# A change to a kernel

A Trainium2 kernel in Tile. Each change is traced through the code before it is run; then its result is given, and at the end why.

## The inputs

From the reference program:

~~~python
D_MODEL = 1024
BATCH = 1
SEQ = 256
DEPTH = 1
HEAD_DIM = 64
SWA_HEADS = 8
SWA_KV_HEADS = 2
SWA_GROUP = SWA_HEADS // SWA_KV_HEADS
WINDOW = 128
DIFF_HEADS = 4
DIFF_VDIM = 2 * HEAD_DIM
BLOCK = 128
D_FF = 2816
CONV_WIDTH = 3
RMS_EPS = 1e-6
NEG_INF = -1e30
SWA_Q = SWA_HEADS * HEAD_DIM
SWA_KV = SWA_KV_HEADS * HEAD_DIM
DIFF_QK = DIFF_HEADS * 2 * HEAD_DIM
DIFF_V = DIFF_HEADS * DIFF_VDIM
IN_COLS = SWA_Q + 2 * SWA_KV + 2 * DIFF_QK + DIFF_V + 2 * D_MODEL
MEM_LEN = 256
CONV_CH = 512
CONV_GROUPS = 8
MOBA_HEADS = 8
MOBA_HEAD_DIM = 64
MOBA_WIDTH = MOBA_HEADS * MOBA_HEAD_DIM
MOBA_BLOCK = 256
MOBA_TOPK = 3
MOBA_QCHUNK = 16
MEM_HEADS = 4
MEM_HEAD_DIM = 128
MEM_WIDTH = MEM_HEADS * MEM_HEAD_DIM
N_BRANCH = 3
IN_SPLITS = [CONV_CH, CONV_CH, CONV_CH, MOBA_WIDTH, MOBA_WIDTH, MOBA_WIDTH, MEM_WIDTH,
             D_MODEL, D_MODEL, D_MODEL]
IN_COLS_2 = sum(IN_SPLITS)
FFN_CONV_WIDTH = 3
EPS = 1e-6
_drawn_inputs = setup_inputs
def setup_inputs(seed=0):
    out = dict(first_inputs(seed))
    for name, value in second_inputs(seed + 1).items():
        if name != "x":
            out[name + "_2"] = value
    return out
def setup_inputs(seed=0):
    import zlib
    import numpy as np
    out = dict(_drawn_inputs(seed))
    spreads = {}
    factors = {'norm1_g': 8.0,
     'swa_sinks': 10.855,
     'diff_lambda': 2.778,
     'diff_subln_g': 8.0,
     'norm2_g': 6.901,
     'conv_b': 8.0,
     'g_mix_2': 3.044,
     'b_gate_2': 8.0,
     'conv_b_2': 24.376,
     'moba_q_gain_2': 32.643,
     'moba_k_gain_2': 31.266,
     'g_mem_2': 8.0,
     'memq_gain_2': 8.0,
     'memk_gain_2': 8.0,
     'g_ffn_2': 15.069,
     'ffn_conv_b_2': 21.249}
    for name, (base, spread) in spreads.items():
        noise = np.random.default_rng([zlib.crc32(name.encode()), seed]).standard_normal(out[name].shape)
        drawn = base * np.exp(spread * noise) if base else spread * noise
        out[name] = __import__('jax').numpy.asarray(drawn.astype(out[name].dtype))
    for name, factor in factors.items():
        out[name] = (out[name] * factor).astype(out[name].dtype)
    return out
~~~

## The kernel

This version passes the check below.

~~~python
from contextlib import ExitStack
import numpy as np
import concourse.bass as bass
import concourse.tile as tile
from concourse import mybir
from concourse._compat import with_exitstack
F32 = mybir.dt.float32
F32R = mybir.dt.float32r
AF = mybir.ActivationFunctionType
ALU = mybir.AluOpType
AX = mybir.AxisListType.X
P = 128
D = 1024
S = 256
NK = D // P
DFF = 2816
NF = DFF // P
EPS = 1e-6
TPU = 8
UNIT = TPU * P
NTILES = 2096
NUNITS = NTILES // TPU
LAM_INIT = 0.2
VEC = [
    ("c", 8), ("b_ada", 48), ("norm1_g", 8), ("norm2_g", 8), ("final_g", 8),
    ("g_mix_2", 8), ("g_mem_2", 8), ("g_ffn_2", 8), ("b_gate_2", 24),
    ("conv_b", 22), ("conv_w", 66), ("conv_b_2", 4), ("conv_w_2", 12),
    ("ffn_conv_b_2", 22), ("ffn_conv_w_2", 66), ("memq_gain_2", 1),
    ("memk_gain_2", 1), ("diff_subln_g", 1), ("moba_q_gain_2", 1), ("moba_k_gain_2", 1),
]
VOFF = {}
NV = 0
for _n, _c in VEC:
    VOFF[_n] = NV
    NV += _c
class Ordered:
    def __init__(self, tc, engine):
        self.tc, self.engine, self.on = tc, engine, False
    def __getattr__(self, name):
        f = getattr(self.engine, name)
        def call(*args, **kw):
            ins = f(*args, **kw)
            if self.on:
                self.tc.keep_in_program_order(ins)
            return ins
        return call
class Weights:
    def __init__(self, act, dve, sp, dram, pool, raw_bufs, part_bufs, ahead, order):
        self.act, self.dve, self.sp, self.dram, self.pool = act, dve, sp, dram, pool
        self.raw_bufs, self.part_bufs, self.ahead = raw_bufs, part_bufs, ahead
        self.order = order
        self.nraw = 0
        self.nhigh = 0
        self.nsplit = 0
        self.raw = {}
        self.parts = {}
        self.pos = 0
        self.side = None
        self.auto = True
    def fetch(self, upto):
        while self.nraw < min(upto, NUNITS):
            t = self.pool.tile([P, UNIT], F32, tag="raw", name=f"raw{self.nraw}", bufs=self.raw_bufs)
            self.sp.dma_start(t, self.dram[self.nraw])
            self.raw[self.nraw] = t
            self.nraw += 1
    def high(self, upto, pieces=1):
        while self.nhigh < min(upto, NUNITS):
            s = self.nhigh
            self.fetch(s + 1)
            self.nhigh += 1
            hi = self.pool.tile([P, UNIT], F32R, tag="whi", name=f"whi{s}", bufs=self.part_bufs)
            lo = self.pool.tile([P, UNIT], F32R, tag="wlo", name=f"wlo{s}", bufs=self.part_bufs)
            self.parts[s] = (hi, lo)
            for c in self.pieces(pieces):
                self.act.activation(hi[:, c], self.raw[s][:, c], AF.Copy)
    def low(self, upto, pieces=1):
        while self.nsplit < min(upto, NUNITS):
            s = self.nsplit
            self.high(s + 1)
            self.nsplit += 1
            src = self.raw.pop(s)
            hi, lo = self.parts[s]
            for c in self.pieces(pieces):
                self.dve.tensor_tensor(lo[:, c], src[:, c], hi[:, c].bitcast(F32), ALU.subtract)
            if self.side is not None:
                next(self.side, None)
            if self.auto:
                self.fetch(s + 1 + self.raw_bufs)
    def split(self, upto, pieces=1):
        for s in range(self.nsplit, min(upto, NUNITS)):
            self.high(s + 1, pieces)
            self.low(s + 1, pieces)
    @staticmethod
    def pieces(n):
        return [slice(i * UNIT // n, (i + 1) * UNIT // n) for i in range(n)]
    def take(self, what, k, c0, n=1):
        for i in range(n):
            self.order.append((what, k, c0 + i * P))
        s, o = divmod(self.pos, TPU)
        assert o + n <= TPU
        self.pos += n
        self.split(s + 1 + self.ahead)
        hi, lo = self.parts[s]
        return hi[:, o * P:(o + n) * P], lo[:, o * P:(o + n) * P]
@with_exitstack
def two_blocks(ctx, tc, order, ada_order, xT, memT, vec, adaw, wst, bias8, ident_d, lam_d, sink_d, out):
    nc = tc.nc
    act, dve, pe, sp = engines = [Ordered(tc, e) for e in (nc.scalar, nc.vector, nc.tensor, nc.sync)]
    cp = ctx.enter_context(tc.tile_pool(name="cp", bufs=1))
    wp = ctx.enter_context(tc.tile_pool(name="wp", bufs=1))
    ap = ctx.enter_context(tc.tile_pool(name="ap", bufs=4))
    rp = ctx.enter_context(tc.tile_pool(name="rp", bufs=2))
    tp = ctx.enter_context(tc.tile_pool(name="tp", bufs=2))
    pp = ctx.enter_context(tc.tile_pool(name="pp", bufs=8, space=bass.MemoryType.PSUM))
    NDEF = 6
    WARM = 12
    T2K = 4
    HN = 6
    PIN1 = False
    HP = 20
    FIRST = 2
    AH = 1, 1, 1, 3, 5
    LEAD, PER, OFFS = 2, 4.0, (0, 4, 7, 10)
    RATES = 0.7, 0.7, 1
    rate = [RATES[0]]
    W = Weights(act, dve, sp, wst, wp, 6, 5, 3, order)
    uid = [0]
    def bank():
        uid[0] += 1
        return pp.tile([P, 512], F32, tag="b", name=f"b{uid[0]}")
    def act8(nm, n=S, dt=F32R):
        return ap.tile([P, NK, 258], dt, tag="act8", name=nm)[:, :, :n]
    def res(nm):
        return rp.tile([P, NK, S], F32, tag="res", name=nm)
    def row(nm):
        return tp.tile([P, S], F32, tag="row", name=nm, bufs=4)
    def tmp(nm, shape, tag, bufs=2, dt=F32):
        uid[0] += 1
        return tp.tile(shape, dt, tag=tag, name=f"{nm}{uid[0]}", bufs=bufs)
    def t1k(nm):
        return tmp(nm, [P, S], "t1k", bufs=6)
    def t2k(nm, shape=(P, 2, S)):
        return tmp(nm, list(shape), "t2k", bufs=T2K)
    def const(nm, n):
        return cp.tile([P, n], F32, name=nm)
    def halves(t):
        return t.rearrange("p (a b) -> p a b", a=2)
    def mm3(o, w, x, first, last):
        pe.matmul(o, w[0], x[0], start=first, stop=False)
        pe.matmul(o, w[0], x[1], start=False, stop=False)
        pe.matmul(o, w[1], x[0], start=False, stop=last)
    def fm_steps(o, what, c, nk, x, per=4):
        for k in range(nk):
            mm3(o, W.take(what, k, c * P), (x[0][:, k], x[1][:, k]), k == 0, k == nk - 1)
            if k % per == per - 1 and k < nk - 1:
                yield
    def fm_chunk(*args):
        for _ in fm_steps(*args):
            pass
    def out_chunks(what, x, then):
        bs = [bank()[:, :S] for _ in range(FIRST)]
        for k in range(NK):
            for c, b in enumerate(bs):
                mm3(b, W.take(what, k, c * P), (x[0][:, k], x[1][:, k]), k == 0, k == NK - 1)
        for c in range(NK):
            if c == NK - 1:
                then()
            if c >= FIRST:
                bs.append(bank()[:, :S])
                fm_chunk(bs[c], what, c, NK, x)
            yield c, bs[c]
    def fm_pairs(chunks, what, k, x):
        for i, (b, c) in enumerate(chunks):
            o = b[:, i % 2 * S:(i % 2 + 1) * S]
            wh, wl = W.take(what, k, c * P)
            skip = i % 2 == 1
            first = pe.matmul(o, wh, x[0], start=k == 0 and not skip, stop=False, skip_group_check=skip)
            if k == 0 and not skip:
                opened = first
            elif k == 0:
                tc.add_manual_dep(first.ins, opened.ins.name,
                                  mybir.DependencyInfo(mybir.DependencyClass.NoSync, mybir.DependencyReason.DATA),
                                  reason="the bank's first product clears it")
            pe.matmul(o, wh, x[1], start=False, stop=False, skip_group_check=skip)
            pe.matmul(o, wl, x[0], start=False, stop=k == NK - 1, skip_group_check=skip)
    def tm_steps(bs, what, c0, x, ks=range(NK), per=2):
        for k in ks:
            wh, wl = W.take(what, k, c0, 4)
            for t in range(2):
                sl = slice(t * P, (t + 1) * P)
                pe.matmul(bs[t], x[0][:, k, sl], wh, start=k == 0, stop=False)
                pe.matmul(bs[t], x[1][:, k, sl], wh, start=False, stop=False)
                pe.matmul(bs[t], x[0][:, k, sl], wl, start=False, stop=k == NK - 1)
            if k % per == per - 1 and k < NK - 1:
                yield
    def tm_product(what, c0, x):
        bs = [bank(), bank()]
        for _ in tm_steps(bs, what, c0, x):
            pass
        return bs
    def split_to(hi, lo, src):
        act.activation(hi, src, AF.Copy)
        dve.tensor_tensor(lo, src, hi.bitcast(F32), ALU.subtract)
    def scaled_split(hi, lo, src, col):
        act.activation(hi, src, AF.Copy, scale=col)
        dve.scalar_tensor_tensor(lo, src, col, hi.bitcast(F32), ALU.mult, ALU.subtract)
    def stt(o, a, s, b, op0, op1):
        dve.scalar_tensor_tensor(o, a, s, b, op0, op1)
    eps = const("eps", 1)
    dve.memset(eps, EPS)
    ones = const("ones", P)
    dve.memset(ones, 1.0)
    warm = const("warm", 1)
    rs = const("rs", 14)
    def table(f, after):
        act.activation(warm, after[:, 0:1], f)
    table(AF.Tanh, eps)
    cold = bank()
    for _ in range(WARM):
        pe.matmul(cold[:, :P], ones, ones, start=True, stop=True)
    mem_sb = res("mem_sb")
    x_sb = res("x_sb")
    vec_sb = const("vec_sb", NV)
    ident = const("ident", P)
    nc.scalar.dma_start(vec_sb, vec)
    nc.scalar.dma_start(ident, ident_d)
    def V(name, k=0, n=1):
        return vec_sb[:, VOFF[name] + k:VOFF[name] + k + n]
    cpool = ctx.enter_context(ExitStack())
    c_all = cpool.enter_context(tc.tile_pool(name="c", bufs=1)).tile([P, D], F32, name="c_all")
    m1 = ctx.enter_context(ExitStack())
    mp = m1.enter_context(tc.tile_pool(name="mix1", bufs=1))
    qa = mp.tile([P, 4, S], F32, name="qa")
    ka = mp.tile([P, S], F32, name="ka")
    va = mp.tile([P, 2, P], F32, name="va")
    qd = mp.tile([P, 4, S], F32, name="qd")
    kd = mp.tile([P, 4, S], F32, name="kd")
    vd = mp.tile([P, 2, 512], F32, name="vd")
    gate = mp.tile([P, 8, 2, S], F32, name="gate")
    bias_sb = mp.tile([P, 20, P], F32, name="bias_sb")
    cs = const("cs", NK)
    mod = const("mod", 48)
    landing = [gate[:, i:i + 2].rearrange("p a b c -> p (a b c)") for i in (0, 2, 4, 6)]
    landing += [t.rearrange("p a b -> p (a b)") for t in (qd, kd, vd, bias_sb[:, 0:8], bias_sb[:, 8:16])]
    NL = len(landing)
    ADA = [f for k in range(NK) for f in (8 + k, k)]
    def ada_block(f, raw):
        dve.tensor_tensor_reduce(raw, raw, c_all, 0.5, V("b_ada", f), ALU.mult, ALU.add, mod[:, f:f + 1])
    def ada_load(queue, to, f):
        queue.dma_start(to, adaw[len(ada_order)])
        ada_order.append(f)
    def load(what):
        for w in what.split():
            if w == "w":
                W.fetch(W.nraw + 1)
            elif w == "a":
                i = len(ada_order)
                ada_load(sp, landing[i % NL], ADA[i])
            else:
                i, to, src = int(w[1]), *((x_sb, xT) if w[0] == "x" else (mem_sb, memT))
                n = 4 if w[0] == "x" else 2
                sp.dma_start(to[:, n * i:n * i + n], src[:, n * i:n * i + n])
    def ada_rest(blocks, buf, queue):
        n = buf.shape[1]
        for i in range(n):
            ada_load(queue, buf[:, i], blocks[i])
        yield
        due = rate[0]
        for i, f in enumerate(blocks):
            while due < 1:
                due += rate[0]
                yield
            due -= 1
            ada_block(f, buf[:, i % n])
            if i + n < len(blocks):
                ada_load(queue, buf[:, i % n], blocks[i + n])
    def add_square(ss, src, k, scale=1.0):
        if k == 0:
            act.activation(ss, src, AF.Square, scale=scale)
        else:
            sq = t1k("sq")
            act.activation(sq, src, AF.Square, scale=scale)
            dve.tensor_tensor(ss, ss, sq, ALU.add)
    def rsqrt_mean(dst, src, n):
        act.activation(dst, src, AF.Sqrt, bias=eps[:, 0:1], scale=1.0 / n)
        dve.reciprocal(dst, dst)
    def token_sums(sums):
        b = bank()
        for i, ss in enumerate(sums):
            for t in range(2):
                pe.matmul(b[:, 2 * i + t:2 * i + t + 1], ss[:, t * P:(t + 1) * P], ones[:, 0:1],
                                 start=True, stop=True)
        return b
    def spread(b, cols):
        for t in range(2):
            pe.matmul(b[:, t * P:(t + 1) * P], cols[:, t:t + 1].to_broadcast((P, P)), ident,
                             start=True, stop=True)
    def rows_rstd(ss, nm, then):
        r, rms, b = row(nm), t1k("rms"), bank()
        pe.matmul(b[:, :S], ones, ss, start=True, stop=True)
        act.activation(rms, b[:, :S], AF.Sqrt, bias=eps[:, 0:1], scale=1.0 / D)
        table(then, rms)
        dve.reciprocal(r, rms)
        return r
    def head_norm(ps, r, nh, dst, gain):
        dh = 512 // nh
        n = [t2k("hn", (P, nh, dh)) for _ in range(2)]
        sq = [x.rearrange("p a b -> p (a b)") for x in n]
        f = tmp("hst", [P, 2, 8], "hst", bufs=1)[:, :, :nh]
        for t in range(2):
            act.activation(sq[t], ps[t], AF.Square, scale=r[:, t:t + 1])
            dve.tensor_reduce(f[:, t], n[t], AX, ALU.add)
        yield
        rsqrt_mean(f, f, dh)
        dve.tensor_tensor(f, f, r.unsqueeze(2).to_broadcast((P, 2, nh)), ALU.mult)
        for t in range(2):
            dve.tensor_tensor(n[t], ps[t].rearrange("p (a b) -> p a b", a=nh),
                              f[:, t].unsqueeze(2).to_broadcast((P, nh, dh)), ALU.mult)
        yield
        for t in range(2):
            b = bank()
            for i in range(4):
                pe.transpose(b[:, i * P:(i + 1) * P], sq[t][:, i * P:(i + 1) * P], ident)
            act.activation(dst[:, :, t * P:(t + 1) * P], b.rearrange("p (a b) -> p a b", a=4), AF.Copy, scale=V(gain))
        yield
    W.auto = False
    W.ahead = 0
    for e in engines:
        e.on = True
    load("m0 w w m1 w w m2 w w")
    mg = act8("mg_hi"), act8("mg_lo")
    kmT = cp.tile([P, 4, S], F32, name="kmT")
    vm = cp.tile([P, 2, 512], F32, name="vm")
    bk, bv = (bank(), bank()), (bank(), bank())
    G1 = const("G1", 8)
    mem_r, r1 = rs[:, 0:2], rs[:, 2:4]
    h = act8("h_hi"), act8("h_lo")
    def mem_operand(ks):
        for k in ks:
            scaled_split(mg[0][:, k], mg[1][:, k], mem_sb[:, k], V("g_mem_2", k))
    def memory_product(bs, c0, ks):
        for _ in tm_steps(bs, "w_mem_kv_2", c0, mg, ks):
            pass
    def sum_squares(src, nm, sums):
        acc = None
        for k in range(0, NK, 2):
            sq = tmp(nm, [P, 2, 384], "s3k", bufs=3)[:, :, :S]
            act.activation(sq, src[:, k:k + 2], AF.Square)
            yield
            if acc is None:
                acc = sq
            else:
                dve.tensor_tensor(acc, acc, sq, ALU.add)
        ss = t1k(nm)
        dve.tensor_tensor(ss, acc[:, 0], acc[:, 1], ALU.add)
        sums.append(ss)
        yield
    def ada_chunk(k):
        ada_block(8 + k, landing[2 * k % NL])
        dve.scalar_tensor_tensor(G1[:, k:k + 1], mod[:, 8 + k:9 + k], 1.0, V("norm1_g", k), ALU.add, ALU.mult)
        ada_block(k, landing[(2 * k + 1) % NL])
    def scaled_rows(ks):
        dve.tensor_tensor(hs[:, ks], x_sb[:, ks], r1.unsqueeze(1).to_broadcast((P, 2, S)), ALU.mult)
    def h_sum(k):
        for t in (h[0][:, k], hs[:, k]):
            act.activation(t, hs[:, k], AF.Identity, scale=G1[:, k:k + 1], bias=mod[:, k:k + 1])
    def h_low(k):
        dve.tensor_tensor(h[1][:, k], hs[:, k], h[0][:, k].bitcast(F32), ALU.subtract)
    mem_operand(range(2))
    act.activation(cs, V("c", 0, 8), AF.Tanh, scale=0.5)
    W.split(1, 2)
    stt(cs, cs, 1.0, V("c", 0, 8), ALU.add, ALU.mult)
    memory_product(bk, 0, range(2))
    W.split(2)
    mem_operand(range(2, 4))
    memory_product(bv, 512, range(2))
    load("m3 x0 x1 w w a a")
    W.split(3)
    memory_product(bk, 0, range(2, 4))
    W.split(4)
    load("w w a a")
    mem_operand(range(4, 6))
    memory_product(bv, 512, range(2, 4))
    W.split(5)
    for i in range(2):
        b = bank()
        for k in range(4):
            pe.matmul(b[:, k * P:(k + 1) * P], cs[:, 4 * i + k:4 * i + k + 1].to_broadcast((P, P)), ident,
                      start=True, stop=True)
        act.activation(c_all[:, i * 512:(i + 1) * 512], b, AF.Copy)
    memory_product(bk, 0, range(4, 6))
    sums = []
    squares = sum_squares(mem_sb, "memsq", sums)
    next(squares)
    W.split(6)
    load("w w a a")
    mem_operand(range(6, 8))
    memory_product(bv, 512, range(4, 6))
    next(squares)
    next(squares)
    W.split(7)
    load("w a a")
    memory_product(bk, 0, range(6, 8))
    table(AF.Sqrt, eps)
    next(squares)
    next(squares)
    hs = res("hs")
    for _ in sum_squares(x_sb, "xsq", sums):
        pass
    W.split(8)
    load("w")
    b = token_sums(sums)
    rsqrt_mean(rs[:, 0:4], b[:, 0:4], D)
    memory_product(bv, 512, range(6, 7))
    b = bank()
    spread(b[:, :S], r1)
    r1 = row("r1")
    act.activation(r1, b[:, :S], AF.Copy)
    scaled_rows(slice(0, 2))
    memory_product(bv, 512, range(7, 8))
    ada_chunk(0)
    W.high(10)
    h_sum(0)
    W.low(9)
    load("w a a")
    h_low(0)
    W.low(10)
    for i in (2, 4, 6):
        scaled_rows(slice(i, i + 2))
    load("w")
    km = kmT.rearrange("p (a b) c -> p a (b c)", a=2)
    for t in range(2):
        act.activation(km[:, t], bk[t], AF.Copy)
    for t in range(2):
        act.activation(vm[:, t], bv[t], AF.Copy, scale=mem_r[:, t:t + 1])
    sinks = const("sinks", 8)
    cols = [6, 7, 8, 9, 10, 11, 12, 13, 4, 5, 0, 1, 2, 3]
    banks = [bank() for _ in range(7)]
    chunks = [(banks[i // 2], c) for i, c in enumerate(cols)]
    def product(k, part=slice(0, 14)):
        fm_pairs(chunks[part], "w_in", k, (h[0][:, k], h[1][:, k]))
    ups = (10, 12, 14, 15, 17, 19, 21, 22)
    loads = ["w a a", "w", "w a a", "w", "w a a"]
    for k in range(NK):
        if k < NK - 1:
            ada_chunk(k + 1)
            W.high(ups[k + 1])
            h_sum(k + 1)
            for u in range(ups[k] + 1, ups[k + 1] + 1):
                W.low(u)
                if loads:
                    load(loads.pop(0))
                else:
                    W.auto = True
                if u == ups[k] + 1:
                    h_low(k + 1)
        else:
            side = ada_rest(list(range(16, 40)), rp.tile([P, 2, D], F32, tag="res", name="ada_buf"), sp)
            next(side)
            W.side = side
        product(k)
    assert W.auto
    sp.dma_start(sinks, sink_d.to_broadcast((P, 8)))
    sp.dma_start(bias_sb, bias8[:, 0:20])
    W.ahead = AH[3]
    for e in engines:
        e.on = False
    for i, dst in enumerate((qd[:, 0:2], qd[:, 2:4], kd[:, 0:2], kd[:, 2:4])):
        act.activation(dst, halves(banks[i]), AF.Copy)
    act.activation(ka, banks[4][:, :S], AF.Copy)
    vaf = t1k("vaf")
    act.activation(vaf, banks[4][:, S:], AF.Copy)
    for i in range(2):
        act.activation(qa[:, 2 * i:2 * i + 2], halves(banks[5 + i]), AF.Copy)
    b = bank()
    for t in range(2):
        pe.transpose(b[:, t * P:(t + 1) * P], vaf[:, t * P:(t + 1) * P], ident)
    act.activation(va, b[:, :S].rearrange("p (a b) -> p a b", a=2), AF.Copy)
    lamb = tmp("lamb", [P, 4, 64], "t1k", bufs=6)
    sp.dma_start(lamb, lam_d.to_broadcast((P, 256)).rearrange("p (a b) -> p a b", a=4))
    lam = const("lam", 4)
    lp = tmp("lp", [P, 2, 64], "t1k", bufs=6)
    dve.tensor_tensor(lp, lamb[:, 0:4:2], lamb[:, 1:4:2], ALU.mult)
    dve.tensor_reduce(lam[:, 0:2], lp, AX, ALU.add)
    act.activation(lam[:, 0:2], lam[:, 0:2], AF.Exp)
    stt(lam[:, 2:3], lam[:, 1:2], -LAM_INIT, lam[:, 0:1], ALU.add, ALU.subtract)
    sub_g = const("sub_g", 1)
    dve.tensor_scalar(sub_g, V("diff_subln_g"), 1.0 - LAM_INIT, None, ALU.mult)
    def bias(off, diag):
        return bias_sb[:, off:diag + 1:diag - off]
    QT = (slice(0, 128), slice(128, 384))
    def causal_scores(q, kk, maps):
        s = tmp("s", [P, 2, 384], "s3k", bufs=3)
        mx = tmp("mx", [P, 16], "mx", bufs=3)
        bs = bank(), bank()
        rows = slice(0, 64), slice(64, 128)
        for b, pr in zip(bs, rows):
            pe.matmul(b[:, 0:128], q[pr, 0:128], kk[pr, 0:128], start=True, stop=True)
        for b, pr in zip(bs, rows):
            pe.matmul(b[:, 128:384], q[pr, 128:256], kk[pr], start=True, stop=True)
        for m in range(2):
            b, bi = bs[m], maps[m][0]
            dve.tensor_tensor_reduce(s[:, m, 0:128], b[:, 0:128], bi[:, 1], 0.125, -3e38,
                                           ALU.add, ALU.max, mx[:, 2 * m:2 * m + 1])
            dve.tensor_tensor_reduce(halves(s[:, m, 128:384]), halves(b[:, 128:384]), bi, 0.125, -3e38,
                                           ALU.add, ALU.max, mx[:, 2 * m + 1:2 * m + 2])
        nm = mx[:, 4:8]
        if maps[0][1] is None:
            dve.tensor_scalar(nm, mx[:, 0:4], -1.0, None, ALU.mult)
        else:
            stt(nm, mx[:, 0:4], -1.0, maps[2], ALU.mult, ALU.min)
        sm = mx[:, 8:12]
        es = None if maps[0][1] is None else mx[:, 12:16]
        for m in range(2):
            for t in range(2):
                i = 2 * m + t
                act.activation(s[:, m, QT[t]], s[:, m, QT[t]], AF.Exp, bias=nm[:, i:i + 1],
                                     accum_out=sm[:, i:i + 1])
            if es is not None:
                act.activation(es[:, 2 * m:2 * m + 2], nm[:, 2 * m:2 * m + 2], AF.Exp, bias=maps[m][1])
        return s, sm, es
    def inverse(sm, es):
        if es is not None:
            dve.tensor_tensor(sm, sm, es, ALU.add)
        dve.reciprocal(sm, sm)
    def turned(p):
        b = bank()
        for i in range(3):
            pe.transpose(b[:, i * P:(i + 1) * P], p[:, i * P:(i + 1) * P], ident)
        pt = tmp("pt", [P, 384], "pt", bufs=4)
        act.activation(pt, b[:, 0:384], AF.Copy)
        return pt
    def pair_attention(q, kk, maps, v, hi, lo):
        p, rs, es = causal_scores(q, kk, maps)
        yield
        inverse(rs, es)
        for m in range(2):
            for t in range(2):
                i = 2 * m + t
                act.activation(p[:, m, QT[t]], p[:, m, QT[t]], AF.Copy, scale=rs[:, i:i + 1])
        yield
        pts = [turned(p[:, m]) for m in range(2)]
        yield
        b = bank()
        o = [b[m * 64:(m + 1) * 64] for m in range(2)]
        for m in range(2):
            pe.matmul(o[m][:, 0:256], v(m, 0), pts[m][:, 0:256], start=True, stop=False)
        for m in range(2):
            pe.matmul(o[m][:, 128:256], v(m, 1), pts[m][:, 256:384], start=False, stop=True)
        act.activation(hi, b[:, :S], AF.Copy)
        dve.tensor_tensor(lo, b[:, :S], hi.bitcast(F32), ALU.subtract)
        yield
    d_out = []
    d_ss = const("d_ss", 8)
    def diff_attention(i):
        p, rs, es = causal_scores(qd[:, i], kd[:, i], [(bias(8 + i, 13 + 2 * i), None)] * 2)
        yield
        inverse(rs, es)
        dve.tensor_scalar(rs[:, 2:4], rs[:, 2:4], lam[:, 2:3], None, ALU.mult)
        for t in range(2):
            act.activation(p[:, 0, QT[t]], p[:, 0, QT[t]], AF.Copy, scale=rs[:, t:t + 1])
            stt(p[:, 0, QT[t]], p[:, 1, QT[t]], rs[:, 2 + t:3 + t], p[:, 0, QT[t]], ALU.mult, ALU.add)
        yield
        pt = turned(p[:, 0])
        yield
        b = bank()
        v = [vd[:, t, i * P:(i + 1) * P] for t in range(2)]
        pe.matmul(b[:, 0:128], pt[:, 0:128], v[0], start=True, stop=True)
        pe.matmul(b[:, 128:256], pt[:, 128:256], v[0], start=True, stop=False)
        pe.matmul(b[:, 128:256], pt[:, 256:384], v[1], start=False, stop=True)
        o = qd[:, i].rearrange("p (a b) -> p a b", a=2)
        act.activation(o, b[:, :S].rearrange("p (a b) -> p a b", a=2), AF.Copy)
        sq = t1k("dsq")
        for t in range(2):
            act.activation(sq[:, t * P:(t + 1) * P], o[:, t], AF.Square, accum_out=d_ss[:, 2 * i + t:2 * i + t + 1])
        d_out.append(o)
        yield
    def diff_norm(hi, lo):
        rsqrt_mean(d_ss, d_ss, P)
        for i in range(4):
            for t in range(2):
                dve.tensor_scalar(d_out[i][:, t], d_out[i][:, t], d_ss[:, 2 * i + t:2 * i + t + 1], None, ALU.mult)
        yield
        for j in range(2):
            b = bank()
            for i in range(2):
                for t in range(2):
                    pe.transpose(b[:, i * S + t * P:i * S + (t + 1) * P], d_out[2 * j + i][:, t], ident)
            scaled_split(hi[:, 2 * j:2 * j + 2], lo[:, 2 * j:2 * j + 2], halves(b), sub_g[:, 0:1])
            yield
    def memory_attention(i, q, hi, lo):
        b = bank()
        for t in range(2):
            pe.matmul(b[:, t * S:(t + 1) * S], q[:, t * P:(t + 1) * P], kmT[:, i], start=True, stop=True)
        sc = P ** -0.5
        mx = tmp("mx", [P, 16], "mx", bufs=3)
        dve.tensor_reduce(mx[:, 0:2], halves(b), AX, ALU.max)
        dve.tensor_scalar(mx[:, 2:4], mx[:, 0:2], -sc, None, ALU.mult)
        p = tmp("pm", [P, 2, S], "s3k", bufs=3)
        for t in range(2):
            act.activation(p[:, t], b[:, t * S:(t + 1) * S], AF.Exp, bias=mx[:, 2 + t:3 + t], scale=sc,
                                 accum_out=mx[:, 4 + t:5 + t])
        yield
        dve.reciprocal(mx[:, 4:6], mx[:, 4:6])
        for t in range(2):
            dve.tensor_scalar(p[:, t], p[:, t], mx[:, 4 + t:5 + t], None, ALU.mult)
        yield
        b = bank()
        for kt in range(2):
            for t in range(2):
                pe.transpose(b[:, kt * S + t * P:kt * S + (t + 1) * P], p[:, t, kt * P:(kt + 1) * P], ident)
        pt = t2k("ptm")
        act.activation(pt, halves(b), AF.Copy)
        yield
        b = bank()
        for kt in range(2):
            pe.matmul(b[:, :S], vm[:, kt, i * P:(i + 1) * P], pt[:, kt], start=kt == 0, stop=kt == 1)
        act.activation(hi, b[:, :S], AF.Copy)
        dve.tensor_tensor(lo, b[:, :S], hi.bitcast(F32), ALU.subtract)
        yield
    def pipeline(units, filler, lead, period, stages):
        done = 0
        for at, i in sorted((lead + period * i + a, i) for i in range(len(units)) for a in stages):
            while done < at:
                next(filler, None)
                done += 1
            with tc.high_priority(offset=HP):
                next(units[i])
        for _ in filler:
            pass
    def rest1():
        bs = [bank(), bank()]
        yield from tm_steps(bs, "w_in", 14 * P, h, per=1)
        for t in range(2):
            act.activation(vd[:, t], bs[t], AF.Copy)
        yield
        for g in range(8):
            b = bank()
            yield from fm_steps(b[:, :S], "w_in", 18 + g, NK, h)
            yield
            yield from fm_steps(b[:, S:], "w_in", 26 + g, NK, h)
            act.activation(gate[:, g], halves(b), AF.Tanh, scale=0.5)
            yield
            if g == HN:
                yield from head_norm((km[:, 0], km[:, 1]), mem_r, 4, kmT, "memk_gain_2")
            if g == 5:
                yield from norm_d
    o = act8("o_hi"), act8("o_lo")
    norm_d = diff_norm(o[0][:, 4:8], o[1][:, 4:8])
    nsink = tmp("nsink", [P, 4, 2, 2], "nsink", bufs=1)
    dve.tensor_scalar(nsink, sinks.rearrange("p (m j) -> p j m", m=2).unsqueeze(3).to_broadcast((P, 4, 2, 2)),
                            -1.0, None, ALU.mult)
    rate[0] = RATES[1]
    units = [diff_attention(j) for j in range(4)]
    for j in range(4):
        units.append(pair_attention(qa[:, j], ka, [(bias(i, 12 + i), sinks[:, i:i + 1]) for i in (j, 4 + j)]
                                    + [nsink[:, j].rearrange("p a b -> p (a b)")],
                                    lambda m, t: va[:, t, m * 64:(m + 1) * 64], o[0][:, j], o[1][:, j]))
    for e in engines:
        e.on = PIN1
    pipeline(units, rest1(), LEAD, PER, OFFS)
    for e in engines:
        e.on = False
    rate[0] = RATES[2]
    g = act8("mg_hi"), act8("mg_lo")
    for c in range(NK):
        b = bank()
        fm_chunk(b[:, S:], "w_branch_diff", c, 4, (o[0][:, 4:], o[1][:, 4:]))
        fm_chunk(b[:, :S], "w_branch_swa", c, 4, o)
        t = gate[:, c]
        stt(t, t, 1.0, halves(b), ALU.add, ALU.mult)
        dve.tensor_tensor(t[:, 0], t[:, 0], t[:, 1], ALU.add)
        split_to(g[0][:, c], g[1][:, c], t[:, 0])
    m1.close()
    m2 = ctx.enter_context(ExitStack())
    fp = m2.enter_context(tc.tile_pool(name="ffn1", bufs=1))
    for _ in W.side:
        pass
    g1h = const("g1h", 8)
    dve.tensor_scalar(g1h, mod[:, 16:24], 0.5, None, ALU.mult)
    G2 = const("G2", 8)
    stt(G2, mod[:, 32:40], 1.0, V("norm2_g", 0, 8), ALU.add, ALU.mult)
    x1 = res("x1")
    y = act8("x1_hi", 258), act8("x1_lo", 258)
    sh = tmp("sh", [P, 8, 2], "sh", bufs=1)
    dve.tensor_copy(sh, mod[:, 24:32].unsqueeze(2).to_broadcast((P, 8, 2)))
    split_to(y[0][:, :, 256:258], y[1][:, :, 256:258], sh)
    ss1 = row("ss1")
    for c, b in out_chunks("w_out", g, lambda: table(AF.Sqrt, ss1)):
        stt(x1[:, c], b, g1h[:, c:c + 1], x_sb[:, c], ALU.mult, ALU.add)
        scaled_split(y[0][:, c, :S], y[1][:, c, :S], x1[:, c], G2[:, c:c + 1])
        add_square(ss1, x1[:, c], c)
    def conv3(o, pad, w, j, n, bias):
        c1, c2 = t1k("c1"), t1k("c2")
        act.activation(c1, pad[:, 2:258], AF.Identity, scale=V(w, 2 * n + j), bias=bias)
        stt(c2, pad[:, 1:257], V(w, n + j), c1, ALU.mult, ALU.add)
        stt(o, pad[:, 0:256], V(w, j), c2, ALU.mult, ALU.add)
    wsum = const("wsum", NF)
    dve.tensor_tensor(wsum, V("conv_w", 0, NF), V("conv_w", NF, NF), ALU.add)
    dve.tensor_tensor(wsum, wsum, V("conv_w", 2 * NF, NF), ALU.add)
    def up_products(j, what, x, n):
        ba, bg = bank(), bank()
        if j == 0:
            for k in range(NK):
                for b, c in ((ba, j), (bg, NF + j)):
                    mm3(b[:, :n], W.take(what, k, c * P), (x[0][:, k], x[1][:, k]), k == 0, k == NK - 1)
        else:
            fm_chunk(ba[:, :n], what, j, NK, x)
            fm_chunk(bg[:, :n], what, NF + j, NK, x)
        return ba, bg
    def up_finish(j, ba, bg, r, fn, bname, wname, shift, hid):
        pad = tmp("pad", [P, 258], "pad", bufs=2)
        bias = V(bname, j)
        if shift:
            act.activation(pad[:, 0:2], ba[:, 256:258], AF.Copy, scale=-1.0)
            bb = tmp("bb", [P, 1], "bb", bufs=3)
            stt(bb, ba[:, 256:257], wsum[:, j:j + 1], bias, ALU.mult, ALU.add)
            bias = bb[:, 0:1]
        else:
            nc.gpsimd.memset(pad[:, 0:2], 0.0)
        if r is None:
            act.activation(pad[:, 2:258], ba[:, :S], AF.Copy)
            gv = bg[:, :S]
        else:
            dve.tensor_tensor(pad[:, 2:258], ba[:, :S], r, ALU.mult)
            gv = t1k("g")
            dve.tensor_tensor(gv, bg[:, :S], r, ALU.mult)
        cv, hv = t1k("cv"), t1k("h")
        conv3(cv, pad, wname, j, NF, bias)
        act.activation(cv, cv, fn)
        if shift:
            stt(hv, gv, bg[:, 256:257], cv, ALU.add, ALU.mult)
        else:
            dve.tensor_tensor(hv, gv, cv, ALU.mult)
        split_to(hid[0][:, j], hid[1][:, j], hv)
    hid = fp.tile([P, NF, S], F32R, name="hid_h"), fp.tile([P, NF, S], F32R, name="hid_l")
    n2 = act8("n2_hi"), act8("n2_lo")
    for j in range(NF):
        if j < NDEF:
            ba, bg = up_products(j, "w_up", y, 258)
            if j == 0:
                r2 = rows_rstd(ss1, "r2", AF.Gelu)
            up_finish(j, ba, bg, r2, AF.Gelu, "conv_b", "conv_w", True, hid)
            if j < 2:
                for k in range(4 * j, 4 * j + 4):
                    t, n = t1k("n"), t1k("n")
                    dve.tensor_tensor(t, x1[:, k], r2, ALU.mult)
                    act.activation(n, t, AF.Identity, scale=G2[:, k:k + 1], bias=mod[:, 24 + k:25 + k])
                    split_to(n2[0][:, k], n2[1][:, k], n)
        else:
            ba, bg = up_products(j, "w_up", n2, S)
            up_finish(j, ba, bg, None, AF.Gelu, "conv_b", "conv_w", False, hid)
        if j == NDEF + 1:
            buf = ap.tile([P, NK, 258], F32, tag="act8", name="ada_buf2").rearrange("p a b -> p (a b)")
            rate[0] = 0.5
            W.side = ada_rest(list(range(40, 48)), buf[:, :2 * D].rearrange("p (a b) -> p a b", a=2), nc.gpsimd)
    for _ in W.side:
        pass
    x2 = res("x2")
    fg = const("fg", 8)
    dve.tensor_tensor(fg, V("final_g", 0, 8), V("g_mix_2", 0, 8), ALU.mult)
    z = act8("x2_hi"), act8("x2_lo")
    s1, s2 = row("s1"), row("s2")
    for c in range(NK):
        b = bank()
        if c == 7:
            table(AF.Sqrt, s1)
        fm_chunk(b[:, :S], "w_down", c, NF, hid)
        stt(x2[:, c], b[:, :S], mod[:, 40 + c:41 + c], x1[:, c], ALU.mult, ALU.add)
        scaled_split(z[0][:, c], z[1][:, c], x2[:, c], fg[:, c:c + 1])
        add_square(s1, x2[:, c], c)
        add_square(s2, x2[:, c], c, V("final_g", c))
    m2.close()
    cpool.close()
    m3 = ctx.enter_context(ExitStack())
    mp = m3.enter_context(tc.tile_pool(name="mix2", bufs=1))
    qT = mp.tile([P, 4, S], F32, name="qT")
    kT = mp.tile([P, 4, S], F32, name="kT")
    qm = mp.tile([P, 4, S], F32, name="qm")
    v2 = mp.tile([P, 2, 512], F32, name="v2")
    cvo = mp.tile([P, 4, S], F32R, name="cvh"), mp.tile([P, 4, S], F32R, name="cvl")
    gate = mp.tile([P, 24, S], F32, name="gate2")
    mask = mp.tile([P, 2, P], F32, name="mask")
    sp.dma_start(mask, bias8[:, 20:22])
    bgh = const("bgh", 24)
    dve.tensor_scalar(bgh, V("b_gate_2", 0, 24), 0.5, None, ALU.mult)
    bq = tm_product("w_in_2", 3072, z)
    rt = rs[:, 8:14]
    bt = token_sums([s1, s2])
    def both(dst1, dst2, src1, src2):
        rsqrt_mean(dst1, src1, D)
        dve.tensor_tensor(dst2, src2, dst1, ALU.mult)
        dve.tensor_tensor(dst2, dst2, dst1, ALU.mult)
        rsqrt_mean(dst2, dst2, D)
    both(rt[:, 0:2], rt[:, 2:4], bt[:, 0:2], bt[:, 2:4])
    dve.tensor_tensor(rt[:, 4:6], rt[:, 2:4], rt[:, 0:2], ALU.mult)
    def turn2(ps, nh, dst, gain):
        u = head_norm(ps, rt[:, 4:6], nh, dst, gain)
        next(u)
        next(u)
        return u
    turns = turn2(bq, 4, qm, "memq_gain_2")
    X2 = res("X2")
    bs = tm_product("w_in_2", 1536, z)
    b = bank()
    spread(b[:, :S], rt[:, 0:2])
    spread(b[:, S:], rt[:, 2:4])
    rf1, rf2 = row("rf1"), row("rf2")
    act.activation(rf1, b[:, :S], AF.Copy)
    act.activation(rf2, b[:, S:], AF.Copy)
    for c in range(NK):
        stt(X2[:, c], x2[:, c], V("final_g", c), rf1, ALU.mult, ALU.mult)
    next(turns)
    turns = turn2(bs, 8, qT, "moba_q_gain_2")
    bs = tm_product("w_in_2", 2048, z)
    n2 = act8("n3_hi"), act8("n3_lo")
    for k in range(NK):
        n = t1k("n")
        stt(n, X2[:, k], V("g_mix_2", k), rf2, ALU.mult, ALU.mult)
        split_to(n2[0][:, k], n2[1][:, k], n)
    next(turns)
    turns = turn2(bs, 8, kT, "moba_k_gain_2")
    bs = tm_product("w_in_2", 2560, z)
    next(turns)
    for t in range(2):
        act.activation(v2[:, t], bs[t], AF.Copy, scale=rt[:, 4 + t:5 + t])
    def rest2():
        for i in range(4):
            b = bank()
            for j, c0 in ((0, 4), (1, 8)):
                yield from fm_steps(b[:, j * S:(j + 1) * S], "w_in_2", c0 + i, NK, n2)
                if j == 0:
                    yield
            cc = t1k("cc")
            act.activation(cc, b[:, :S], AF.Copy)
            pad = tmp("pad", [P, 258], "pad", bufs=2)
            nc.gpsimd.memset(pad[:, 0:2], 0.0)
            dve.tensor_tensor(pad[:, 2:258], b[:, S:], cc, ALU.mult)
            cv = t1k("cv")
            conv3(cv, pad, "conv_w_2", i, 4, V("conv_b_2", i))
            yield
            b = bank()
            yield from fm_steps(b[:, :S], "w_in_2", i, NK, n2)
            yv = t1k("y")
            dve.tensor_tensor(yv, b[:, :S], cv, ALU.mult)
            split_to(cvo[0][:, i], cvo[1][:, i], yv)
            yield
        for g in range(12):
            b = bank()
            for j in range(2):
                yield from fm_steps(b[:, j * S:(j + 1) * S], "w_in_2", 28 + 2 * g + j, NK, n2)
                if j == 0:
                    yield
            for j in range(2):
                i = 2 * g + j
                act.activation(gate[:, i], b[:, j * S:(j + 1) * S], AF.Tanh, scale=0.5, bias=bgh[:, i:i + 1])
            yield
    o = act8("o2_hi"), act8("o2_lo")
    units = [memory_attention(j, qm[:, j], o[0][:, 4 + j], o[1][:, 4 + j]) for j in range(4)]
    for j in range(4):
        units.append(pair_attention(qT[:, j], kT[:, j], [(mask, None)] * 2,
                                    lambda m, t, j=j: v2[:, t, j * P + m * 64:j * P + (m + 1) * 64],
                                    o[0][:, j], o[1][:, j]))
    pipeline(units, rest2(), 1, 7, (0, 3, 5, 7))
    g = act8("mg2_hi"), act8("mg2_lo")
    for c in range(NK):
        b, b2 = bank(), bank()
        fm_chunk(b[:, :S], "w_br_conv_2", c, 4, cvo)
        fm_chunk(b[:, S:], "w_br_mem_2", c, 4, (o[0][:, 4:], o[1][:, 4:]))
        fm_chunk(b2[:, :S], "w_br_moba_2", c, 4, o)
        ts = []
        for i, src in ((0, b[:, :S]), (2, b[:, S:]), (1, b2[:, :S])):
            t = t1k("m")
            stt(t, gate[:, 8 * i + c], 1.0, src, ALU.add, ALU.mult)
            ts.append(t)
        dve.tensor_tensor(ts[0], ts[0], ts[1], ALU.add)
        dve.tensor_tensor(ts[0], ts[0], ts[2], ALU.add)
        split_to(g[0][:, c], g[1][:, c], ts[0])
    m3.close()
    m4 = ctx.enter_context(ExitStack())
    fp = m4.enter_context(tc.tile_pool(name="ffn2", bufs=1))
    x3 = res("x3")
    y = act8("x3_hi"), act8("x3_lo")
    ss2 = row("ss2")
    for c, b in out_chunks("w_o_2", g, lambda: table(AF.Sqrt, ss2)):
        stt(x3[:, c], b, 0.5, X2[:, c], ALU.mult, ALU.add)
        scaled_split(y[0][:, c], y[1][:, c], x3[:, c], V("g_ffn_2", c))
        add_square(ss2, x3[:, c], c)
    hid = fp.tile([P, NF, S], F32R, name="hid2_h"), fp.tile([P, NF, S], F32R, name="hid2_l")
    n2 = act8("n4_hi"), act8("n4_lo")
    for j in range(NF):
        if j < NDEF:
            ba, bg = up_products(j, "w_up_2", y, S)
            if j == 0:
                r4 = rows_rstd(ss2, "r4", AF.Silu)
            up_finish(j, ba, bg, r4, AF.Silu, "ffn_conv_b_2", "ffn_conv_w_2", False, hid)
            if j < 2:
                for k in range(4 * j, 4 * j + 4):
                    n = t1k("n")
                    stt(n, x3[:, k], V("g_ffn_2", k), r4, ALU.mult, ALU.mult)
                    split_to(n2[0][:, k], n2[1][:, k], n)
        else:
            ba, bg = up_products(j, "w_up_2", n2, S)
            up_finish(j, ba, bg, None, AF.Silu, "ffn_conv_b_2", "ffn_conv_w_2", False, hid)
    for c in range(NK):
        b = bank()
        fm_chunk(b[:, :S], "w_down_2", c, NF, hid)
        ov = t1k("o")
        dve.tensor_tensor(ov, b[:, :S], x3[:, c], ALU.add)
        sp.dma_start(out[:, c], ov)
    m4.close()
    assert W.pos == NTILES, W.pos
def _bias():
    i = np.arange(P)[:, None]
    off, diag = i + P - np.arange(P)[None], i - np.arange(P)[None]
    off, diag = off.astype(np.float32), diag.astype(np.float32)
    none = np.float32(-1e30)
    b = np.zeros((P, 22, P), np.float32)
    for h in range(8):
        b[:, h] = np.where(off < P, -(2.0 ** -(h + 1)) * off, none)
        b[:, 12 + h] = np.where(diag >= 0, -(2.0 ** -(h + 1)) * diag, none)
    for h in range(4):
        b[:, 8 + h] = -(2.0 ** (-2 * (h + 1))) * off
    b[:, 21] = np.where(diag >= 0, 0.0, none)
    return b * np.float32(8.0)
def _columns(inp):
    cols = []
    for name, n in VEC:
        a = np.asarray(inp[name]).reshape(-1)
        if a.size == 64:
            a = np.concatenate([a, a])
        cols.append(a.reshape(n, P).T)
    return np.ascontiguousarray(np.concatenate(cols, axis=1))
def kernel(**inputs):
    import concourse.bacc as bacc
    from concourse.bass_utils import run_bass_kernel_spmd
    inp = {k: np.asarray(v) for k, v in inputs.items()}
    f32 = mybir.dt.float32
    def fm(a):
        return np.ascontiguousarray(a.reshape(S, NK, P).transpose(2, 1, 0))
    nc = bacc.Bacc("TRN2", target_bir_lowering=False, num_devices=1)
    arrays, args = {}, []
    def give(name, a):
        a = np.ascontiguousarray(a)
        arrays[name] = a
        args.append(nc.dram_tensor(name, a.shape, f32, kind="ExternalInput").ap())
    stream = np.zeros((NUNITS, P, UNIT), np.float32)
    give("in_x_dram", fm(inp["x"][0]))
    give("in_mem_dram", fm(inp["mem_2"][0]))
    give("in_vec_dram", _columns(inp))
    give("in_ada_dram", np.zeros((6 * NK, P, D), np.float32))
    give("in_w_dram", stream)
    give("in_bias_dram", _bias())
    give("in_ident_dram", np.eye(P, dtype=np.float32))
    give("in_lam_dram", inp["diff_lambda"][0].reshape(1, 256))
    give("in_sink_dram", inp["swa_sinks"][0].reshape(1, 8))
    out = nc.dram_tensor("out_0_dram", (P, NK, S), f32, kind="ExternalOutput").ap()
    order, ada_order = [], []
    with tile.TileContext(nc) as tc:
        two_blocks(tc, order, ada_order, *args, out)
    w_in = inp["w_in"][0]
    heads = np.concatenate([np.r_[j * 64:j * 64 + 64, (4 + j) * 64:(4 + j) * 64 + 64] for j in range(4)])
    mats = {n: inp[n][0] for n in ("w_branch_diff", "w_out", "w_up", "w_down")}
    mats["w_in"] = np.concatenate([w_in[:, :512][:, heads], w_in[:, 512:]], axis=1)
    mats["w_branch_swa"] = inp["w_branch_swa"][0][heads]
    for n in ("w_mem_kv_2", "w_in_2", "w_br_conv_2", "w_br_moba_2", "w_br_mem_2", "w_o_2", "w_up_2", "w_down_2"):
        mats[n] = inp[n]
    packed = arrays["in_w_dram"]
    for i, (n, k, c0) in enumerate(order):
        b, o = divmod(i, TPU)
        packed[b][:, o * P:(o + 1) * P] = mats[n][k * P:(k + 1) * P, c0:c0 + P]
    assert sorted(ada_order) == list(range(6 * NK))
    for i, f in enumerate(ada_order):
        arrays["in_ada_dram"][i] = inp["w_ada"][0][:, f * P:(f + 1) * P].T
    r = run_bass_kernel_spmd(nc, [arrays], core_ids=[0])
    got = r.results[0]["out_0_dram"]
    return np.ascontiguousarray(got.transpose(2, 1, 0).reshape(1, S, D))
~~~

## The check

Each version is built for the chip and then run in the instruction-level simulator with its race detector on. The run must end, and the outputs must be finite and agree with the reference within bounds. A version can fail by a data race, a semaphore race, a deadlock, NaN or inf, wrong values, a read of memory that it has not written, or a refusal by the build. The simulator fills memory that was never written with NaN and refuses most reads of bytes that still belong to an earlier tile. Tile gives a tile its slot at its first write; tiles of one tag take their slots in the order in which the code first writes them, while other ready work may be reordered; a deadlock over slots is found when the kernel is built. The race detector takes semaphore waits and drains, with what follows from them, as order. Queue order serves between TensorE's matmuls and transposes, except in the row-tile case below; on another engine it does not order a compute instruction's write after an earlier compute instruction's read, whatever the distance. It also counts as data races, when nothing orders them, two engines on one PSUM bank and 32-partition quadrant, reads included; two matmuls from different row tiles of one tiling mode into one bank and quadrant; and two Pool instructions in which different Q7 cores both read or both write the same 16 partitions, the cores being counted from each operand's start partition. A wait on an engine's compute instruction covers its earlier compute instructions. Most reads of SBUF or PSUM bytes last written under another tensor's name are refused, padding included.

## Change 1, to the kernel above

~~~diff
--- before.py
+++ after.py
@@ -309,6 +309,7 @@
         f = tmp("hst", [P, 2, 8], "hst", bufs=1)[:, :, :nh]
         for t in range(2):
             act.activation(sq[t], ps[t], AF.Square, scale=r[:, t:t + 1])
+            act.on = False
             dve.tensor_reduce(f[:, t], n[t], AX, ALU.add)
         yield
         rsqrt_mean(f, f, dh)
@@ -377,11 +378,15 @@
     load("m3 x0 x1 w w a a")
     W.split(3)
     memory_product(bk, 0, range(2, 4))
+    sums = []
+    squares = sum_squares(mem_sb, "memsq", sums)
+    next(squares)
     W.split(4)
     load("w w a a")
     mem_operand(range(4, 6))
     memory_product(bv, 512, range(2, 4))
     W.split(5)
+    next(squares)
     for i in range(2):
         b = bank()
         for k in range(4):
@@ -389,28 +394,24 @@
                       start=True, stop=True)
         act.activation(c_all[:, i * 512:(i + 1) * 512], b, AF.Copy)
     memory_product(bk, 0, range(4, 6))
-    sums = []
-    squares = sum_squares(mem_sb, "memsq", sums)
+    mem_operand(range(6, 8))
     next(squares)
-    W.split(6)
-    load("w w a a")
-    mem_operand(range(6, 8))
-    memory_product(bv, 512, range(4, 6))
-    next(squares)
-    next(squares)
-    W.split(7)
-    load("w a a")
-    memory_product(bk, 0, range(6, 8))
-    table(AF.Sqrt, eps)
     next(squares)
     next(squares)
     hs = res("hs")
     for _ in sum_squares(x_sb, "xsq", sums):
         pass
+    table(AF.Sqrt, eps)
+    W.split(6)
+    load("w w a a")
+    memory_product(bv, 512, range(4, 6))
+    b = token_sums(sums)
+    rsqrt_mean(rs[:, 0:4], b[:, 0:4], D)
+    W.split(7)
+    load("w a a")
+    memory_product(bk, 0, range(6, 8))
     W.split(8)
     load("w")
-    b = token_sums(sums)
-    rsqrt_mean(rs[:, 0:4], b[:, 0:4], D)
     memory_product(bv, 512, range(6, 7))
     b = bank()
     spread(b[:, :S], r1)
@@ -642,6 +643,7 @@
             act.activation(gate[:, g], halves(b), AF.Tanh, scale=0.5)
             yield
             if g == HN:
+                act.on = True
                 yield from head_norm((km[:, 0], km[:, 1]), mem_r, 4, kmT, "memk_gain_2")
             if g == 5:
                 yield from norm_d
~~~

### Trace

1. The hunks in order.
 - `head_norm`: `act.on = False` after each Square. It touches only the flag of the ACT wrapper.
 - Prologue, early part: `sums`, `squares` and the first `next(squares)` go before `W.split(4)`, the second after `W.split(5)`. Tags s3k and later t1k; source `mem_sb`.
 - Prologue, late part: `mem_operand(range(6, 8))` and three `next(squares)` follow the `bk` product of k 4..5. Then come the x squares, the Sqrt table, unit 5 with its product, `token_sums` and `rsqrt_mean`, then units 6 and 7. Touches `mg`, `rs[:, 0:4]`, tags raw/whi/wlo/b.
 - `rest1`: `act.on = True` before `head_norm` at g == 6.

2. Does the generator still finish? `sum_squares` yields once for each k in 0, 2, 4, 6 and once after `sums.append(ss)`: five steps. After the change the calls are one before `W.split(4)`, one after `W.split(5)`, three after `mem_operand(range(6, 8))`: five. So `sums` holds the memory sum before the x loop appends the second, and `token_sums(sums)` gives columns 0:2 to memory and 2:4 to x, as `mem_r, r1 = rs[:, 0:2], rs[:, 2:4]` expects.

3. Are the sources loaded? The first square reads `mem_sb[:, 0:2]` (m0), the second 2:4 (m1), the third 4:6 (m2), the fourth 6:8. m3 writes 6:8 and heads `load("m3 x0 x1 w w a a")`, traced before all of these; x0 and x1 cover all eight rows of `x_sb`. Tile supplies the DMA waits.

4. s3k has three slots. Memory squares take A (kept as `acc`), B, C. The fourth needs B, released by the add of B, which is traced before the third square. The fifth allocation, the first x square, can take C, whose add precedes the fourth square. A is freed by the final `ss` add, traced before the x loop. Every release is traced ahead of the write that needs it, so pinned ACT and DVE order forms no cycle. t1k gets two tiles out of six.

5. Weight units: a two-k `memory_product` uses 8 tiles, one unit. `bk` 4..5 is unit 4, covered by `W.split(5)`. Then `W.split(6)` precedes `bv` 4..5 (unit 5), `W.split(7)` precedes `bk` 6..7 (unit 6), and `W.split(8)` the two halves of unit 7. The order of tiles taken is bk, bv, bk, bv as before, and `order` is recorded by `take` anyway.

6. Could a raw load wait on something behind it? Eight units are fetched by the m3 load; units 6 and 7 reuse slots of units 0 and 1, already lowered. `load("w w a a")` after `W.split(4)` brings 8 and 9 (slots of 2, 3). The one after `W.split(6)` brings 10 and 11 (slots of 4, 5), then 12 after split 7 and 13 after split 8. Part slots: five; unit 5 needs unit 0's, whose product was traced first. Each wait points backward.

7. Ada loads: two, two, two and two give indices 0..7 before `ada_chunk(0)`; the next pair, 8 and 9, follows it, and 9 % 9 = 0 reuses `landing[0]` after `ada_block(8, ...)` read it. The order is unchanged.

8. PSUM: `bk` and `bv` hold four banks with open groups while `token_sums` now runs between them. Would its `start=True` clear their bits? The Trainium skill's PSUM page confines that clear to the bank written, and `bank()` gives `token_sums` a bank of its own. Bank first-write order remains the two `c_all` banks, token sums, spread; at most eight are live.

9. Does `hs` overwrite live data? Tag res has two slots, so `hs` takes the place of `mem_sb`. Its first write is `scaled_rows(slice(0, 2))`, after `mem_operand(range(6, 8))` and all memory squares, so all readers that the release waits on are traced before it. `mg[:, 6:8]` is written before its readers, the k 6..7 products.

10. `rsqrt_mean(rs[:, 0:4], ...)` now runs earlier; its readers `spread(b[:, :S], r1)`, the `vm` copies and the `head_norm` with `mem_r` come later. `b` is rebound only after use. The Sqrt table call writes only `warm`; the compiler puts a table load before every activation that needs one, so the Copies between cause no wrong result.

11. The flag: `act.on = True` at g == 6 is followed in the same `next` by `head_norm` up to its first yield. The t = 0 Square is pinned, then the flag is off before t = 1. No attention unit runs between. One pinned Square must follow earlier traced ACT work only, which is consistent with trace order, and its t2k slots are free. The body of `keep_in_program_order` is not printed; nothing shown makes a backward-pointing order unsatisfiable. Assigning an attribute on `act` does not rebind the closure name. Later `turn2` calls find the flag already off.

12. Weighing: no fault found. The riskiest new access is the x squares and `token_sums` placed ahead of `W.split(6)`, making pinned ACT wait on x; the line `load("m3 x0 x1 w w a a")`, traced earlier with x ahead of its weight loads, closes it. The forecast is a pass, with residual doubt over the lone pinned Square.

Verdict before the run: it passes the check (chance of passing: 90 in 100).

### Result

The version passed the check.

## Why change 1 passed

A near version deadlocked:

~~~text
DeadlockException: Deadlock detected!
Tile hs_269 (needed by I-348, InstTensorTensor from kernel.py::42) is waiting for a slot of tag 'res' of pool 'rp' (bufs=2); all of that tag's slots are held by mem_sb_93, x_sb_94.
Tile raw14_367 (needed by I-368, InstDMACopy from kernel.py::42) is waiting for a slot of tag 'raw' of pool 'wp' (bufs=6); all of that tag's slots are held by raw10_288, raw11_290, raw12_315, raw13_335, raw8_215, raw9_217.
If the tiles on a line above must be live at the same time, raise bufs= for their tag or give some of them another tag.
  line 960, in kernel: with tile.TileContext(nc) as tc:
~~~

From that version to this one:

~~~diff
--- before.py
+++ after.py
@@ -379,4 +379,7 @@
     W.split(3)
     memory_product(bk, 0, range(2, 4))
+    sums = []
+    squares = sum_squares(mem_sb, "memsq", sums)
+    next(squares)
     W.split(4)
     load("w w a a")
@@ -384,4 +387,5 @@
     memory_product(bv, 512, range(2, 4))
     W.split(5)
+    next(squares)
     for i in range(2):
         b = bank()
@@ -392,6 +396,8 @@
     memory_product(bk, 0, range(4, 6))
     mem_operand(range(6, 8))
+    next(squares)
+    next(squares)
+    next(squares)
     hs = res("hs")
-    sums = []
     for _ in sum_squares(x_sb, "xsq", sums):
         pass
@@ -401,5 +407,5 @@
     memory_product(bv, 512, range(4, 6))
     b = token_sums(sums)
-    rsqrt_mean(r1, b[:, 0:2], D)
+    rsqrt_mean(rs[:, 0:4], b[:, 0:4], D)
     W.split(7)
     load("w a a")
@@ -424,9 +430,4 @@
         scaled_rows(slice(i, i + 2))
     load("w")
-    sums = []
-    for _ in sum_squares(mem_sb, "memsq", sums):
-        pass
-    b = token_sums(sums)
-    rsqrt_mean(mem_r, b[:, 0:2], D)
     km = kmT.rearrange("p (a b) c -> p a (b c)", a=2)
     for t in range(2):
~~~

The easiest break is the slot of `hs`. Tag `res` of pool `rp` has `bufs=2`, held by `mem_sb` and `x_sb`, and `x_sb` is still read by `scaled_rows`, so `hs` needs `mem_sb` released before its first write in `scaled_rows(slice(0, 2))`.

Here the last reads of `mem_sb` come earlier: `mem_operand(range(6, 8))` and the memory squares, whose three last `next(squares)` precede even `hs = res("hs")`. The release therefore looks only backward.

The near version ran `sum_squares(mem_sb, "memsq", sums)` after the remaining `scaled_rows` calls. With `e.on = True` the engines keep program order in this region. The memory squares on ACT stood behind `h_sum(0)`, which reads `hs`, while `hs` waited for those squares to release `mem_sb`. The message fits that: `hs_269`, needed by I-348, an InstTensorTensor (likely the first `scaled_rows`), waits while `mem_sb_93` and `x_sb_94` hold the slots. The `raw14_367` line is likely a consequence: `W.low(9)`, which frees `raw8_215`, is traced on DVE behind the same `scaled_rows`.

The slot rule comes from the message and from the statement that Tile gives a slot at the first write; the pinned order comes from `keep_in_program_order`, whose body is not printed.

On a chip. No chip run of this version is shown, and a pass in the simulator leaves that open.

The trace in hindsight. The forecast was right. One step is false in part: step 12 places `token_sums` ahead of `W.split(6)`, but the code traces it after that split and after the `bv` product of k 4..5, as step 1 says. Only the x squares stand ahead of `W.split(6)`.

Step 9 decided it: two `res` slots, first write of `hs` in `scaled_rows(slice(0, 2))`, all memory reads traced before it. The near version's message confirms that this order is what matters. Step 12 put the x squares and `token_sums` forward as the riskiest access instead; the near version already had the x squares there, and its message names `mem_sb`.

The recounts agree: five `next(squares)` for five yields, eight raw units after the m3 load, raw 13 as the last load before `ada_chunk(0)`, nine landing buffers.

Step 11 rested on the unprinted body of `keep_in_program_order`. The pass settles for this build its doubt about the lone pinned Square.

To carry over. When a change moves reads of a tile whose tag has no spare slot, on engines held in program order, check that the tile's last reader is traced before the first write of the next tile that needs its slot.
